# A change to a kernel

A Trainium2 kernel in raw Bass. Each change is traced through the code before it is run; then its result is given, and at the end why.

## The inputs

From the reference program:

~~~python
D_MODEL = 1024
BATCH = 1
SEQ = 256
DEPTH = 1
MEM_LEN = 256
EPS = 1e-6
D_FF = 2816
FFN_RES_WEIGHT = 0.5
CONV_A_WIDTH = D_MODEL
CONV_A_K = 3
SSM_D_INNER = 2 * D_MODEL
SSM_HEAD_DIM = 64
SSM_HEADS = SSM_D_INNER // SSM_HEAD_DIM
SSM_GROUPS = 4
SSM_STATE = 128
SSM_CONV_K = 4
SSM_CHUNK = 128
SSM_CONV_CH = SSM_D_INNER + 2 * SSM_GROUPS * SSM_STATE
XATTN_HEADS = 4
XATTN_HEAD_DIM = D_MODEL // XATTN_HEADS
XATTN_SCALE = 1.0 / math.sqrt(XATTN_HEAD_DIM)
IN_SIZES = (CONV_A_WIDTH, CONV_A_WIDTH, CONV_A_WIDTH,
            SSM_D_INNER, SSM_CONV_CH, SSM_HEADS,
            D_MODEL, D_MODEL)
D_IN_PROJ = sum(IN_SIZES)
IN_SPLITS = tuple(int(v) for v in np.cumsum(IN_SIZES)[:-1])
DEPTH_2 = 2
N_A_LAYERS = DEPTH_2 // 2
N_B_LAYERS = DEPTH_2 - N_A_LAYERS
GDN_HEADS = 6
GDN_DK = 128
GDN_DV = 128
GDN_QK_W = GDN_HEADS * GDN_DK
GDN_V_W = GDN_HEADS * GDN_DV
CONV_K = 4
CHUNK = 64
SWA_HEADS = 12
SWA_KV_HEADS = 2
SWA_DH = 64
SWA_GROUP = SWA_HEADS // SWA_KV_HEADS
def setup_inputs(seed=0):
    out = dict(first_inputs(seed))
    for name, value in second_inputs(seed + 1).items():
        if name != "x":
            out[name + "_2"] = value
    return out
def setup_inputs(seed=0):
    import zlib
    import numpy as np
    out = dict(_drawn_inputs(seed))
    spreads = {}
    factors = {'ffn1_norm': 3.738,
     'ssm_conv_b': 3.065,
     'ssm_d': 6.445,
     'ssm_norm': 4.315,
     'xattn_norm': 8.0,
     'mem_norm': 8.0,
     'ffn2_norm': 6.115,
     'ln_mix_2': 3.074,
     'ln_ffn_2': 2.882,
     'ln_mem_2': 8.0,
     'gdn_norm_2': 5.333,
     'swa_sinks_2': 43.401,
     'ln_kv_2': 8.0}
    for name, (base, spread) in spreads.items():
        noise = np.random.default_rng([zlib.crc32(name.encode()), seed]).standard_normal(out[name].shape)
        drawn = base * np.exp(spread * noise) if base else spread * noise
        out[name] = jnp.asarray(drawn.astype(out[name].dtype))
    for name, factor in factors.items():
        out[name] = (out[name] * factor).astype(out[name].dtype)
    return out
~~~

## The kernel

This version passes the check below. Parts that the changes do not touch are left out, as marked.

~~~python
from contextlib import ExitStack
import numpy as np
import concourse.bass as bass
from concourse import mybir
F32 = mybir.dt.float32
F32R = mybir.dt.float32r
I32 = mybir.dt.int32
ALU = mybir.AluOpType
ACT = mybir.ActivationFunctionType
AX = mybir.AxisListType
P = 128
S = 256
D = 1024
KT = D // P
# ... lines 15 to 18 left out
PLAN = [
    ("ffn0_up", 22), ("ffn0_down", 11),
    ("short_cv", 8), ("short_b", 4), ("short_out", 4), ("gate_a", 4),
    ("xbc", 12), ("dt", 1), ("z", 8), ("gate_b", 4),
    ("mem_k", 4), ("mem_v", 4), ("ssm_out", 8), ("mix", 4),
    ("xq", 4), ("xo", 4), ("ffn1_up", 22), ("ffn1_down", 11),
    ("mem2k", 2), ("mem2v", 2), ("qkv", 9), ("ba", 1), ("gz", 3), ("mq0", 1), ("wo0", 4),
# ... lines 26 to 33 left out
ORDER = [
    ("ffn0_up", 22, "pair"), ("ffn0_down", 11, "acc"),
    ("gate_a", 4, "pair"), ("short_cv", 8, "row"), ("short_b", 4, "row"), ("short_out", 4, "pair"),
    ("dt", 1, "row"), ("xbc", 12, "row"), ("z", 8, "pair"), ("gate_b", 4, "pair"),
    ("ssm_out", 8, "acc"), ("mem_k", 4, "row"), ("mix", 4, "proj"), ("mem_v", 4, "pair"),
    ("xq", 4, "row"), ("xo", 4, "proj"), ("ffn1_up", 22, "pair"), ("ffn1_down", 11, "acc"),
    ("mem2k", 2, "row"), ("mem2v", 2, "pair"), ("ba", 1, "row"), ("qkv", 9, "row"),
# ... lines 41 to 44 left out
NUM = {name: n for name, n, _ in ORDER}
KIND = {name: kind for name, _, kind in ORDER}
PIECES, P0, G0, A0 = [], {}, {}, {}
# ... lines 48 to 94 left out
         "ln_mix_a", "ln_ffn_a", "ln_kv_2", "ln_mix_b", "ln_ffn_b", "ln_final_2"]
PC = {}
_p = 0
for _name, _n in [(g, 8) for g in GAINS] + [
        ("conv_a", 24), ("ssm_conv", 96), ("ssm_conv_b", 24), ("ssm_d", 16), ("ssm_norm", 16),
        ("dt_bias", 1), ("a_log", 1), ("gdn_conv", 72), ("gdn_norm", 1), ("gdn_dt_bias", 1),
        ("gdn_a_log", 1), ("sinks", 12), ("inv_freq", 1), ("eps", 1)]:
    PC[_name] = _p
    _p += _n
NPAR = _p
UPDATES = ["ffn0_down", "mix", "xo", "ffn1_down", "final", "wo0", "ffn2_down", "wo1", "ffn3_down"]
NORM = {
    "mix": ("ffn0_down", "mix_norm"), "xattn": ("mix", "xattn_norm"), "ffn1": ("xo", "ffn2_norm"),
    "final": ("ffn1_down", "final_norm"), "mix_a": ("final", "ln_mix_a"), "ffn2": ("wo0", "ln_ffn_a"),
    "kv": ("ffn2_down", "ln_kv_2"), "ffn3": ("wo1", "ln_ffn_b"), "out": ("ffn3_down", "ln_final_2"),
}
STAT = {"ffn0": 0}
for _i, _name in enumerate(NORM):
# ... lines 113 to 119 stand in the diff
    if name in WIDE:
        return [2 * r % 4, 2 * r % 4 + 1]
    if name.startswith("ffn"):
        return [2 - j % 3]
    if name in ("mq1", "q1") and r < G0["q1"] + 3:
        return [(G0["mq1"] + (r - G0["mq1"]) % 2) % 4]
    return [4] if (name, j) == ("gz", 2) else [r % 4]
def freed_for(r, b):
    return max([e + 1 for e in range(r) if b in banks_of(e)], default=0)
DONE0 = {"short_b": 0, "xbc": 4, "qkv": 16}
S0 = {}
_s = 0
for _name, _n, _kind in ORDER:
    S0[_name] = _s
    _s += _n // 2 if _kind == "pair" else 0
XN = {n: i for i, n in enumerate(["mix", "xattn", "mix_a", "kv", "out"])}
def build(nc, x_in, mem_in, mem2_in, pos_in, w_in, par_in, ident_in, ones_in, tri_in, lvl_in, rope_in,
          band_in, out):
    ctx = ExitStack()
    with ctx:
# ... lines 140 to 148 left out
        u_both = place("u_both", [P, KT, 2, S], F32R, 72)
        u_hi, u_lo = u_both[:, :, 0, :], u_both[:, :, 1, :]
# ... lines 151 to 153 left out
        WB = HB + 44
# ... lines 155 to 183 left out
        xbc = place("xbc", [P, 24, S], F32, WB)
# ... lines 185 to 202 left out
        qkv = place("qkv", [P, 18, S], F32, WB)
# ... lines 204 to 248 left out
        bank = [ctx.enter_context(nc.psum_tensor(f"bank{i}", [P, 2, S], F32)) for i in range(8)]
# ... lines 250 to 259 left out
        hi_made, split_done, piece_done, row_free = sem("hi_made"), sem("split_done"), sem("piece_done"), sem("row_free")
        unit_done, unit_free = sem("unit_done"), sem("unit_free")
# ... lines 262 to 264 left out
        for s in ("loaded_x0", "loaded_x1", "loaded_par", "loaded_const", "loaded_mem", "loaded_mem2", "loaded_lvl", "loaded_pos", "loaded_band",
                  "still_set", "first_low", "ffn_act", "ffn_t", "ffn_hi", "ffn_lo", "short_act", "short_cv", "conv_tap", "conv_first", "conv_act", "short_hi",
                  "row_done", "short_lo", "row_step", "scratch", "bc_landed0", "bc_landed1", "seg", "seg_exp", "decay", "skip_diag", "y_mm", "y_gated",
# ... lines 268 to 273 left out
        W = sems
        def bank_of(u):
            return bank[5 + u % 3]
        def done(stage, n=None):
            return P0[stage] + 2 * (NUM[stage] if n is None else n)
# ... lines 279 to 300 left out
        def sum_bank(stage):
            return bank_of(U0["bacols"] + 2) if stage == "qkv" else bank[4]
# ... lines 303 to 342 left out
        def _(sp):
            for q, (c, h) in enumerate(PIECES):
# ... lines 345 to 351 left out
                if q >= RAW:
                    sp.wait_ge(piece_done, q - RAW + 1)
# ... lines 354 to 402 left out
        def _(pe):
            mm = nc.tensor.matmul
            def row_stage(name, hi, lo, ready=None, tiles=2, sub=None, halves=(0, 1)):
                j0, n = sub or (0, NUM[name])
                for j in range(j0, j0 + n):
                    b = row_bank(G0[name] + j)
                    if name == "q1" and j:
                        pe.wait_ge(row_free, G0[name] + j - 1)
                    elif freed_for(G0[name] + j, banks_of(G0[name] + j)[0]):
                        pe.wait_ge(row_free, freed_for(G0[name] + j, banks_of(G0[name] + j)[0]))
                    for h in halves:
                        q = P0[name] + 2 * j + h
                        pe.wait_ge(split_done, q + 1)
                        for t in range(tiles):
                            for k in range(4):
                                if ready and j == j0 and t == 0:
                                    ready(4 * h + k)
                                a = slice(k * S + t * P, k * S + t * P + P)
                                w1, w0, kt = w_hi[:, q % HI, a], w_lo[:, q % RAW, a], 4 * h + k
                                first, last = h == 0 and t == 0 and k == 0, h == 1 and t == tiles - 1 and k == 3
                                mm(b[:, t, :], w1, hi[:, kt, :], start=first, stop=False, skip_group_check=True)
                                mm(b[:, t, :], w1, lo[:, kt, :], start=False, stop=False, skip_group_check=True)
                                m = mm(b[:, t, :], w0, hi[:, kt, :], start=False, stop=last, skip_group_check=True)
                        m.then_inc(piece_done, 1)
            def wide_stage(name, both, ready=None, sub=None):
                j0, n = sub or (0, NUM[name])
                for j in range(j0, j0 + n):
                    r = G0[name] + j
                    for h in range(2):
                        q = P0[name] + 2 * j + h
                        pe.wait_ge(split_done, q + 1)
                        for t in range(2):
                            b = tile_bank(r, t)
                            if h == 0 and freed_for(r, banks_of(r)[t]):
                                pe.wait_ge(row_free, freed_for(r, banks_of(r)[t]))
                            for k in range(4):
                                if ready and j == j0 and t == 0:
                                    ready(4 * h + k)
                                a, kt = slice(k * S + t * P, k * S + t * P + P), 4 * h + k
                                mm(b[:], w_hi[:, q % HI, a], both[:, kt, :, :], start=kt == 0, stop=False, skip_group_check=True)
                                m = mm(b[:, 0, :], w_lo[:, q % RAW, a], both[:, kt, 0, :], start=False, stop=kt == KT - 1, skip_group_check=True)
                        m.then_inc(piece_done, 1)
            def nat_piece(name, j, h, b, hi, lo, between=None, ready=None):
# ... lines 446 to 457 left out
                m.then_inc(piece_done, 1)
# ... lines 459 to 470 left out
            def pair_stage(name, hi, lo, ready=None, between=None, sub=None):
                for p, h in sub or [(p, h) for p in range(NUM[name] // 2) for h in range(2)]:
                    q = P0[name] + 4 * p + 2 * h
                    pe.wait_ge(split_done, q + 2)
                    for s in range(2):
# ... lines 476 to 479 left out
                        if s:
                            m.then_inc(piece_done, 2)
# ... lines 482 to 485 left out
            def acc_stage(name, ready, first=None, halfway=None, at=None, lead=0, between=None, tail=2):
                n = 2 * NUM[name]
# ... lines 488 to 502 left out
                for q in range(n - tail):
# ... lines 504 to 511 left out
                    m.then_inc(piece_done, 1)
# ... lines 513 to 521 left out
                for q in range(n - tail, n - 2):
                    part(q, 1, 0)
                    part(q, 1, 1).then_inc(piece_done, 1)
# ... lines 525 to 530 left out
                part(n - 2, 1, 1).then_inc(piece_done, 1)
                part(n - 1, 1, 1).then_inc(piece_done, 1)
            def proj_stage(name, hi, lo, ready, halfway=None, pairs=(0, 1)):
                for p in pairs:
                    for h, s in ((0, 0), (0, 1), (1, 0), (1, 1)) if p == 0 else ((0, 0), (1, 0), (0, 1), (1, 1)):
# ... lines 536 to 539 left out
                        if s:
                            m.then_inc(piece_done, 2)
# ... lines 542 to 545 left out
            def first_pair(name, hi, lo, kts, ready):
                for kt in kts:
# ... lines 548 to 559 left out
                    if kt in (3, 5):
                        m.then_inc(piece_done, 2)
# ... lines 562 to 592 left out
            def ffn(f, between, ready, before_down=None, halfway=None, late=None):
# ... lines 594 to 596 left out
                for j in range(11):
# ... lines 598 to 604 left out
                    for h, s in parts if f or j else parts[2:]:
# ... lines 606 to 610 left out
                        m = half_pair(bank[FB[r % 3]], u_hi, u_lo, s, q, ready if j == 0 else None)
                        if s:
                            m.then_inc(piece_done, 2)
# ... lines 614 to 671 left out
            def first_piece(c, ready):
                for k in range(4):
# ... lines 674 to 680 left out
                    for s in range(2):
                        b, a = bank[FB[s]][:, c, :], slice(s * P, s * P + P)
                        mm(b, u_hi[:, k, a], w_hi[:, c, w], start=k == 0 and c == 0, stop=False, skip_group_check=True)
                        mm(b, u_hi[:, k, a], w_lo[:, c, w], start=False, stop=False, skip_group_check=True)
                        m = mm(b, u_lo[:, k, a], w_hi[:, c, w], start=False, stop=False, skip_group_check=True)
                m.then_inc(piece_done, 1)
# ... lines 687 to 699 left out
            for s in range(2):
                for h in range(2):
                    q = P0["gate_a"] + 2 * h
                    pe.wait_ge(split_done, q + 2)
                    m = half_pair(bank[(g + s) % 4], u_hi, u_lo, s, q, mix_ready)
                    if s:
                        m.then_inc(piece_done, 2)
                    elif h:
                        m.then_inc(s0_done, 1)
            pair_stage("gate_a", u_hi, u_lo, sub=[(1, 0), (1, 1)])
            wide_stage("short_cv", u_both)
            wide_stage("short_b", u_both)
            pair_stage("short_out", h_hi, h_lo, lambda s, kt: pe.wait_ge(W["short_lo"], kt // 2 + 1))
            row_stage("dt", u_hi, u_lo, tiles=1)
            def x_turn(i):
                pe.wait_ge(W["conv_act"], 2 * i + 2)
                for c in range(2):
                    b = start_unit(U0["xn"] + 2 * i + c)
                    for t in range(4):
# ... lines 719 to 725 stand in the diff
                    for c in range(2):
                        nc.tensor.transpose(b[:, 0, 32 * c:32 * c + 32], rows[6][0:32, c * P:c * P + P], ident[0:32, 0:32])
                        m = nc.tensor.transpose(b[:, 0, 64 + 32 * c:96 + 32 * c], rows[7][0:32, c * P:c * P + P], ident[0:32, 0:32])
                    m.then_inc(unit_done, 1)
                elif 7 <= j < 11:
                    x_turn(j - 7)
            def half(name, p, h):
                pair_stage(name, u_hi, u_lo, sub=[(p, h)])
            def y_heads(hg):
                g = hg // 2
                if hg == 0:
                    pe.wait_ge(unit_free, U0["xatt"])
                if hg % 2 == 0 and g >= 2:
                    pe.wait_ge(W["y_lo"], 2 * g - 2)
                pe.wait_ge(W["decay"], hg + 1)
                pe.wait_ge(W["skip_diag"], hg + 1)
                for hh in range(4):
                    o = slice(256 * (hg % 2) + 64 * hh, 256 * (hg % 2) + 64 * hh + 64)
                    b0, b1, d = flat(y_bank(g, 0)), flat(y_bank(g, 1)), dec[hg % 3]
# ... lines 745 to 754 left out
                for t in range(2):
                    for c in range(2):
                        o = slice(256 * (hg % 2) + P * t, 256 * (hg % 2) + P * t + P)
                        m = mm(flat(y_bank(g, c))[:, o], xbc[:, 2 * hg + t, c * P:c * P + P], diag_d[:, 2 * hg + t, :], start=False,
# ... lines 759 to 768 left out
            def scores(g):
                b = start_unit(U0["cb"] + g)
                mm(b[:, 0, :], xbc[:, 16 + g, 0:P], xbc[:, 20 + g, :], start=True, stop=True)
                mm(b[:, 1, 0:P], xbc[:, 16 + g, P:S], xbc[:, 20 + g, P:S], start=True, stop=True).then_inc(unit_done, 1)
# ... lines 773 to 806 left out
            acc_stage("ssm_out", lambda q: pe.wait_ge(W["y_lo"], 8 if q >= 12 else 6), None, lambda: merged_turn(0),
                      (8, lambda: mem_sum(0, sq_mem, tile_bank(G0["mem_k"] + 1, 1))), 5, lambda: y_turn(3))
            wide_stage("mem_k", mm_both, lambda kt: pe.wait_ge(mem_lo, kt // 2 + 1), sub=(0, 1))
            merged_turn(1)
            pe.wait_ge(m_sd, 1)
            for j in range(1, 4):
                wide_stage("mem_k", mm_both, sub=(j, 1))
            proj_stage("mix", u_hi, u_lo, lambda s, kt: pe.wait_ge(W["m_lo"], 2 * s + kt // 4 + 1))
            pair_stage("mem_v", mm_hi, mm_lo, sub=[(0, 0), (0, 1)])
            turn("xattn", 0, xn)
            pair_stage("mem_v", mm_hi, mm_lo, sub=[(1, 0)])
            turn("xattn", 1, xn)
            pair_stage("mem_v", mm_hi, mm_lo, sub=[(1, 1)])
            wide_stage("xq", u_both, both_ready("xattn"))
            pe.wait_ge(row_free, G0["xq"] + 4)
            run(attention("xatt", lambda i: [q_t[:, 2 * i + d, :] for d in range(2)], lambda i: [k_t[:, 2 * i + d, :] for d in range(2)],
                      lambda i, mc, t: v_n[:, mc, i * S + t * P:i * S + t * P + P], pr_x, pt_x))
            proj_stage("xo", h_hi, h_lo, lambda s, kt: pe.wait_ge(unit_free, out_unit("xatt", kt // 2) + 1),
                       lambda: turn("ffn1", 0))
            def gain_and_mem2():
                for n in range(2):
                    b = start_unit(U0["gfin"] + n)
                    pe.wait_ge(W["gain_diag"], 1)
                    for k in range(4):
                        m = mm(quads(b)[:, k, :], ones[:], gdiag[:, 4 * n + k, :], start=k == 0, stop=k == 3, skip_group_check=True)
                    m.then_inc(unit_done, 1)
                mem_sum(1, sq_main, bank[NB])
            def banks_read():
                pe.wait_ge(unit_free, U0["bacols"])
                pe.wait_ge(m_sd, 2)
            ffn(1, lambda s: turn("ffn1", 1) if s == 0 else None, split_ready("ffn1"), banks_read, late=gain_and_mem2)
            wide_stage("mem2k", um_both, lambda kt: pe.wait_ge(mem_lo, 4 + kt // 2 + 1))
            turn("mix_a", 0, xn)
            pair_stage("mem2v", um_hi, um_lo, sub=[(0, 0)])
            turn("mix_a", 1, xn)
# ... lines 842 to 848 stand in the diff
                    n = j - 5
                    pe.wait_ge(W["gl_sq"], n + 4)
                    for t in range(2):
                        r = 2 * n + t
                        for g in range(2):
                            m = mm(bank[NB][32 * g:32 * g + 32, 0, :], ones_at[:, 37 - r:69 - r], l2sq[(n + 3 * g) % 4][:, t, :],
                                   start=r == 0, stop=r == 5)
                    m.then_inc(W["gl_sum"], 1)
            def spread(stage, n, rows_):
                b = start_unit(U0[stage] + n)
                for t in range(2):
                    m = mm(b[:, t, :], pick[:, (0 if stage == "gc" else 6) + 2 * n + t, :], rows_[:], start=True, stop=True)
                m.then_inc(unit_done, 1)
            b = start_unit(U0["bacols"])
            pe.wait_ge(W["g_step"], len(GDN_STEPS))
            for c in range(2):
                m = nc.tensor.transpose(b[:, 0, 64 * c:64 * c + 38], grow[6][0:38, c * P:c * P + P], ident[0:38, 0:38])
            m.then_inc(unit_done, 1)
            pe.wait_ge(W["picks"], 3)
            spread("gc", 0, grow[6])
            spread("gc", 1, grow[6])
            row_stage("mq0", u_hi, u_lo, halves=(0,))
            pe.wait_ge(W["gl_rs"], 2)
            spread("gc", 2, grow[6])
            b = start_unit(U0["lcols"])
            for c in range(2):
                m = nc.tensor.transpose(b[:, 0, 64 * c:64 * c + 38], lrow[0:38, c * P:c * P + P], ident[0:38, 0:38])
            m.then_inc(unit_done, 1)
            spread("kb", 0, brow)
            row_stage("mq0", u_hi, u_lo, halves=(1,))
            spread("kb", 1, brow)
            spread("kb", 2, brow)
            def gate(j, h):
                g = G0["gz"] + j
                if h == 0:
                    pe.wait_ge(row_free, freed_for(g, banks_of(g)[0]))
                nat_piece("gz", j, h, bank[g % 4 if j < 2 else NB], u_hi, u_lo)
            def extra(kind, n):
                b = bank[EXTRA_BANK[kind, n]]
                if (kind, n) == LAST_EXTRAS[0]:
                    pe.wait_ge(W["vb_made"], 4)
                    pe.wait_ge(W["ex_free"], 1)
                if kind == "vb":
# ... lines 892 to 894 left out
                    for h in range(3):
                        m = nc.tensor.transpose(quads(b)[:, h, :], qkv[:, 12 + h0 + h, c * P:c * P + P], ident[:])
                else:
                    mm(b[:, 0, :], qkv[:, 6 + n, 0:P], qkv[:, n, :], start=True, stop=True)
                    m = mm(b[:, 1, 0:P], qkv[:, 6 + n, P:S], qkv[:, n, P:S], start=True, stop=True)
# ... lines 900 to 933 left out
            for h in range(6):
# ... lines 935 to 937 left out
                mm(b[:, 0, :], qkv[:, 6 + h, 0:P], kb[:, h, :], start=True, stop=True)
                mm(b[:, 1, 0:P], qkv[:, 6 + h, P:S], kb[:, h, P:S], start=True, stop=True).then_inc(unit_done, 1)
# ... lines 940 to 1005 left out
            def half_tiles(s, kts):
                for kt in kts:
# ... lines 1008 to 1013 left out
                    mm(b, u_hi[:, kt, a], w_hi[:, q % HI:q % HI + 2, c], start=first, stop=False)
                    mm(b, u_hi[:, kt, a], w_lo[:, q % RAW:q % RAW + 2, c], start=False, stop=False)
                    m = mm(b, u_lo[:, kt, a], w_hi[:, q % HI:q % HI + 2, c], start=False, stop=last)
                    if last and s == 0:
                        m.then_inc(acc_part, 1)
                    if s and kt in (3, 5):
                        m.then_inc(piece_done, 2)
# ... lines 1021 to 1047 left out
            proj_stage("wo0", u_hi, u_lo, None, lambda: turn("ffn2", 0), pairs=(1,))
# ... lines 1049 to 1051 left out
            for s in range(2):
                if s:
                    turn("kv", 1, xn)
                for kt in range(KT):
# ... lines 1056 to 1060 left out
                    if s and kt % 4 == 3:
                        m.then_inc(piece_done, 1)
            row_stage("kv_k", h_hi, h_lo)
# ... lines 1064 to 1118 left out
            row_stage("mq1", u_hi, u_lo)
            rotate(0)
            row_stage("q1", u_hi, u_lo, sub=(0, 1))
# ... lines 1122 to 1124 left out
            row_stage("q1", u_hi, u_lo, sub=(1, 1), halves=(0,))
            rotate(1)
            turns(0)
            row_stage("q1", u_hi, u_lo, sub=(1, 1), halves=(1,))
            turns(1)
            turns(2)
            row_stage("q1", u_hi, u_lo, sub=(2, 1), halves=(0,))
# ... lines 1132 to 1136 left out
            row_stage("q1", u_hi, u_lo, sub=(2, 1), halves=(1,))
# ... lines 1138 to 1166 left out
        def _(act):
            fn = nc.scalar.activation
            def col(name, i=0, p0=0, p1=P):
                return par[p0:p1, PC[name] + i:PC[name] + i + 1]
            def load(dst, src, s):
                act.dma_start(dst, src).then_inc(W[s], 16)
            load(par[:], par_in, "loaded_par")
            fed = [0]
            def feed(n):
                for q in range(fed[0], min(n, NPIECE)):
                    act.wait_ge(raw_landed[q % RAW], 16 * (q // RAW) + 16)
                    if q >= HI:
                        act.wait_ge(piece_done, q - HI + 1)
# ... lines 1180 to 1191 left out
            def root(name, s=None):
                a = slice(0, 2) if s is None else slice(s, s + 1)
                act.wait_ge(n_sq, 2 * STAT[name] + (2 if s is None else s + 1))
                fn(stat_of(name, "root")[:, a], stat_of(name, "sum")[:, a], ACT.Sqrt, bias=col("eps"), scale=1.0 / D).then_inc(n_sd, 2 if s is None else 1)
            def normalised(name, s):
                act.wait_ge(n_rs, 2 * STAT[name] + s + 1)
                for k4 in range(2):
                    a = slice(512 * k4, 512 * k4 + 512)
                    fn(xn[:, s, a], x[:, s, a], ACT.Identity, scale=stat_of(name, "rstd")[:, s:s + 1]).then_inc(n_xn, 1)
            def hi_part(name, s, gain, dst=u_hi, turn=None, fed_to=None):
                for kt in range(KT):
# ... lines 1203 to 1208 left out
                    fn(dst[:, kt, s * P:s * P + P], turned(turn or name, s, kt), ACT.Identity, scale=col(gain, kt)).then_inc(n_hi, 1)
# ... lines 1210 to 1213 left out
            def mem_root(k, r, b):
                act.wait_ge(m_sum, k + 1)
                fn(r[:], b[:, 0, :], ACT.Sqrt, bias=col("eps"), scale=P / D).then_inc(m_sd, 1)
            def mem_hi_part(k, sq, dst):
                for q in range(4):
                    act.wait_ge(m_t, 4 * k + q + 1)
                    fn(dst[:, 2 * q:2 * q + 2, :], sq[:, 2 * q:2 * q + 2, :], ACT.Copy).then_inc(mem_hi, 1)
# ... lines 1221 to 1223 left out
            def ffn(f, early, before_down=None, beside=None):
                name, norm = f"ffn{f}_up", f"ffn{f}"
                def gate(j, s):
                    r = 2 * j + s
                    if s:
                        act.wait_ge(piece_done, done(name, 2 * j + 2))
# ... lines 1230 to 1233 left out
                    fn(act_g[j % 2][:, s, :], bank[FB[r % 3]][:, 0, :], ACT.Silu,
                       scale=stat_of(norm, "rstd")[:, s:s + 1]).then_inc(W["ffn_act"], 1)
# ... lines 1236 to 1259 left out
                else:
                    after(d + 16)
                    feed(d + 24)
                    fn(warm[:, f:f + 1], col("eps"), ACT.Sqrt)
            def attention(stage, scale, probs):
                heads, per, h0 = HEADS[stage], PER[stage], HEAD0[stage]
                def out_hi(o):
# ... lines 1267 to 1270 left out
                    else:
                        i = fn(u_hi[:, out_tile(stage, o), :], b[:, 0, :], ACT.Copy)
                    i.then_inc(W["at_hi"], 1)
                done_ = 0
                for i, kind in enumerate(heads):
                    act.wait_ge(W["at_max"], h0 + i + 1)
                    for c in range(2):
                        m = fn(probs[i % 4][:, c, :], bank[i % 4][:, c, :], ACT.Exp, bias=stat(1, i)[:, c:c + 1], scale=scale,
                               accum_out=stat(2, i)[:, c:c + 1])
                        if kind == "s":
                            m = fn(stat(3, i)[:, c:c + 1], col("sinks", i - 4), ACT.Exp, bias=stat(1, i)[:, c:c + 1])
# ... lines 1282 to 1291 left out
            for kt in range(KT):
                if kt % 4 == 0:
                    act.wait_ge(W[f"loaded_x{kt // 4}"], 16)
                fn(u_hi[:, kt, :], xf[:, kt, :], ACT.Identity, scale=col("ffn1_norm", kt)).then_inc(n_hi, 2)
# ... lines 1296 to 1318 left out
            for p in range(2):
                a = P0["gate_a"] + 4 * p
                after(a + 1)
                for s in range(2):
                    if s:
                        act.wait_ge(piece_done, a + 4)
                    else:
                        act.wait_ge(s0_done, S0["gate_a"] + p + 1)
                    fn(y_a[:, s, 512 * p:512 * p + 512], flat(bank[(G0["gate_a"] + 2 * p + s) % 4]), ACT.Sigmoid).then_inc(row_free, 1)
                after(a + 3)
            for j in range(4):
                g, a = G0["short_cv"] + 2 * j, P0["short_cv"] + 4 * j
                after(a)
                after(a + 2)
            for j in range(4):
                after(P0["short_b"] + 2 * j)
                act.wait_ge(W["row_done"], DONE0["short_b"] + j + 1)
                fn(h_hi[:, 2 * j:2 * j + 2, :], cc[:, 2 * j:2 * j + 2, :], ACT.Copy).then_inc(W["short_hi"], 1)
            for p in range(2):
                after(P0["short_out"] + 4 * p)
                after(P0["short_out"] + 4 * p + 2)
            def conv(stage, wname, bname, dst, k, n, then=lambda j: None):
# ... lines 1341 to 1356 stand in the diff
                        first(j)
                    if j >= 1:
                        second(j - 1)
                    then(j)
            def bc_load(hg):
                src = acs_dram[4 * hg:4 * hg + 4, :].rearrange("h s -> (h s)").rearrange("(o n) -> o n", o=1)
                act.dma_start(bc[hg % 2][:].rearrange("p h s -> p (h s)"), src.to_broadcast([P, 4 * S])).then_inc(W[f"bc_landed{hg % 2}"], 16)
            def beside(j):
                r, steps = rows, ROW_STEPS
                if j == 1:
                    chain(act, W["row_step"], steps, "exp", lambda: fn(r[2][0:32, :], r[1][0:32, :], ACT.Exp, scale=-1.0))
                if j == 2:
                    chain(act, W["row_step"], steps, "ln", lambda: fn(r[3][0:32, :], r[1][0:32, :], ACT.Ln))
                if j == 7:
                    act.wait_ge(W["row_step"], len(ROW_STEPS))
                    act.dma_start(acs_dram, rows[7][0:32, :]).then_inc(W["scratch"], 16)
                if j == 9:
                    act.wait_ge(W["scratch"], 16)
                    bc_load(0)
# ... lines 1376 to 1378 left out
            chain(act, W["row_step"], ROW_STEPS, "alog", lambda: fn(rows[5][0:32, 0:1], col("a_log", 0, 0, 32), ACT.Exp))
            conv("xbc", "ssm_conv", "ssm_conv_b", xbc, 4, 12, beside)
            def evict(name, p, dst):
                for s in range(2):
                    if s:
                        act.wait_ge(piece_done, P0[name] + 4 * p + 4)
                    else:
                        act.wait_ge(s0_done, S0[name] + p + 1)
                    i = fn(dst[:, s, 512 * p:512 * p + 512], flat(bank[(G0[name] + 2 * p + s) % 4]), ACT.Tanh, scale=0.5)
# ... lines 1388 to 1391 left out
            def decays(hg):
# ... lines 1393 to 1396 left out
                for hh in range(4):
                    fn(d[:, hh, P:S], bc[hg % 2][:, hh, P:S], ACT.Exp, bias=cols[:, 2, 4 * hg + hh:4 * hg + hh + 1], scale=-1.0)
# ... lines 1399 to 1404 left out
            def skip(hg):
                for t in (2 * hg, 2 * hg + 1):
                    m = fn(diag_d[:, t, :], ident[:], ACT.Identity, scale=col("ssm_d", t))
# ... lines 1408 to 1413 left out
            def y_hi(g):
                for c in range(2):
                    act.wait_ge(W["y_t"], 2 * g + c + 1)
                    for t in range(4):
                        m = fn(h_hi[:, 4 * g + t, c * P:c * P + P], quads(y_bank(g, c))[:, t, :], ACT.Identity, scale=col("ssm_norm", 4 * g + t))
# ... lines 1419 to 1457 left out
            mem_root(0, rs, tile_bank(G0["mem_k"] + 1, 1))
# ... lines 1459 to 1461 left out
            def merged_hi(s):
                for d in range(2):
                    i = 2 * s + d
                    act.wait_ge(W["mg_t"], i + 1)
                    fn(four(u_hi, d, s), quads(bank[4 + i]), ACT.Copy).then_inc(W["m_hi"], 1)
# ... lines 1467 to 1469 left out
            after(P0["mem_k"] + 7)
# ... lines 1471 to 1492 left out
            def mem2_sums(j):
                if j == 5:
                    mem_squares(1, sq_main)
                if j == 10:
                    for n in range(2):
                        act.wait_ge(unit_done, U0["gfin"] + n + 1)
                        fn(gfin[:, 512 * n:512 * n + 512], flat(bank_of(U0["gfin"] + n)), ACT.Copy, scale=float(P)).then_inc(unit_free, 1)
# ... lines 1500 to 1504 left out
            after(P0["mem2k"] - 1)
# ... lines 1506 to 1508 left out
            after(P0["mem2k"])
# ... lines 1510 to 1512 left out
            after(P0["mem2k"] + 1)
            after(P0["mem2k"] + 3)
# ... lines 1515 to 1519 left out
            def l2(j):
                r, steps = grow, GDN_STEPS
                if j == 1:
                    chain(act, W["g_step"], steps, "exp", lambda: fn(r[2][0:6, :], r[1][0:6, :], ACT.Exp, scale=-1.0))
                if j == 2:
                    chain(act, W["g_step"], steps, "ln", lambda: fn(r[3][0:6, :], r[1][0:6, :], ACT.Ln))
                if j == 5:
                    chain(act, W["g_step"], steps, "bexp", lambda: fn(r[6][32:38, :], r[4][32:38, :], ACT.Exp, scale=-1.0))
                n = j - 1
                if 0 <= n < 6:
# ... lines 1530 to 1532 left out
                    fn(l2sq[n % 4][:], qkv[:, 2 * n:2 * n + 2, :], ACT.Square).then_inc(W["gl_sq"], 1)
                if j == 7:
                    act.wait_ge(W["gl_sum"], 3)
                    fn(lrow[0:38, :], bank[NB][0:38, 0, :], ACT.Sqrt, bias=col("eps", 0, 0, 38)).then_inc(W["gl_root"], 1)
            after(P0["ba"] - 1)
            act.wait_ge(row_free, G0["ba"] + 1)
            chain(act, W["g_step"], GDN_STEPS, "alog", lambda: fn(grow[5][0:6, 0:1], col("gdn_a_log", 0, 0, 6), ACT.Exp))
            conv("qkv", "gdn_conv", None, qkv, 4, 9, l2)
            def gate(j):
                act.wait_ge(piece_done, done("gz", j + 1))
# ... lines 1543 to 1551 left out
            def memory_exp(i):
                act.wait_ge(W["at_max"], HEAD0["matt0"] + i + 1)
                for c in range(2):
                    m = fn(pr_m[i][:, c, :], memory_bank(i)[:, c, :], ACT.Exp, bias=stat(1, i)[:, c:c + 1], scale=0.125,
                           accum_out=stat(2, i)[:, c:c + 1])
                m.then_inc(W["at_exp"], 1)
            def memory_hi(o):
                u = tail_unit(f"O{o}")
                act.wait_ge(unit_done, u + 1)
                fn(u_hi[:, 6 + o, :], bank_of(u)[:, 0, :], ACT.Copy).then_inc(W["at_hi"], 1)
            for n in range(4):
                c, h0, b = n // 2, 3 * (n % 2), quads(bank[EXTRA_BANK["vb", n]])
                act.wait_ge(W["ex_done"], n + 1)
                for h in range(3):
                    at_beta = 64 * c + 32 + h0 + h
                    m = fn(vb[:, c, h0 + h, :], b[:, h, :], ACT.Copy, scale=cols[:].rearrange("p a h -> p (a h)")[:, at_beta:at_beta + 1])
# ... lines 1568 to 1586 left out
            def o_hi(n):
                u, c, g = tail_unit(f"N{n}"), n // 2, n % 2
                act.wait_ge(unit_done, u + 1)
                fn(u_hi[:, 3 * g:3 * g + 3, c * P:c * P + P], quads(bank_of(u), 3), ACT.Identity, scale=col("gdn_norm")).then_inc(W["go_hi"], 1)
# ... lines 1591 to 1639 left out
            def normalise(i):
                act.wait_ge(W["at_rec"], i + 1)
                for c in range(2):
                    p = pr[i % 4][:, c, 0:P if i >= 4 and c == 0 else S]
                    m = fn(p, p, ACT.Identity, scale=stat(5, i)[:, c:c + 1])
# ... lines 1645 to 1650 left out
            for i in range(16):
# ... lines 1652 to 1654 left out
                for c in range(2):
                    n = P if i >= 4 and c == 0 else S
                    m = fn(pr[i % 4][:, c, 0:n], score_banks[i % 3][:, c, 0:n], ACT.Exp, bias=stat(1, i)[:, c:c + 1], scale=0.125,
                           accum_out=stat(2, i)[:, c:c + 1])
                if i >= 4:
                    m = fn(stat(3, i), stat(1, i), ACT.Exp, bias=col("sinks", i - 4))
# ... lines 1661 to 1677 left out
            def out_part(s, kts):
                for kt in kts:
                    if kt % 4 == 0:
                        act.wait_ge(n_t, 4 * TURN["out"] + 2 * s + kt // 4 + 1)
                    fn(out_t[:, kt, s * P:s * P + P], turned("out", s, kt), ACT.Identity, scale=col("ln_final_2", kt)).then_inc(W["out_made"], 1)
# ... lines 1683 to 1691 left out
        def _(dve):
            v = nc.vector
            def col(name, i=0, p0=0, p1=P):
                return par[p0:p1, PC[name] + i:PC[name] + i + 1]
# ... lines 1696 to 1699 left out
            def lo_part(name, s, gain, hi=u_hi, lo=u_lo, turn=None):
                turn = turn or name
                a = slice(s * P, s * P + P)
                for kt in range(KT):
                    if kt % 4 == 0:
                        dve.wait_ge(n_hi, 16 * SPL[name] + 8 * s + kt + 4)
                    v.scalar_tensor_tensor(out=lo[:, kt, a], in0=turned(turn, s, kt), scalar=col(gain, kt), in1=hi[:, kt, a].bitcast(F32),
                                           op0=ALU.mult, op1=ALU.subtract).then_inc(n_lo, 1)
            def add(change, s, d, scale=1.0):
                name, k = change, UPDATES.index(change)
                if KIND[name] == "proj":
                    if s:
                        dve.wait_ge(piece_done, P0[name] + 4 * d + 4)
                    else:
                        dve.wait_ge(acc_part, A0[name] + d + 1)
                elif s and d:
                    dve.wait_ge(piece_done, done(name))
# ... lines 1717 to 1720 left out
                v.scalar_tensor_tensor(out=x[:, s, a], in0=flat(b), scalar=scale, in1=x[:, s, a],
# ... lines 1722 to 1736 left out
                        dve.wait_ge(W["ffn_act"], 22 * f + 2 * j + s + 1)
                        v.scalar_tensor_tensor(out=hid[j % 2][:, s, :], in0=bank[FB[(2 * j + s) % 3]][:, 1, :],
                                               scalar=stat_of(norm, "rstd")[:, s:s + 1], in1=act_g[j % 2][:, s, :],
                                               op0=ALU.mult, op1=ALU.mult).then_inc(row_free, 1)
                if before_down:
                    before_down()
                hid_lo(f, 10)
            def summed(stage, j, out):
                for t in range(2):
                    m = v.tensor_reduce(out[:, t, :], tile_bank(G0[stage] + j, t)[:].rearrange("p a c -> p c a"), AX.X, ALU.add)
                m.then_inc(row_free, 1)
            def sum_rows(stage, dst, j0=0, n=None):
                for j in range(j0, n if n is not None else NUM[stage]):
                    dve.wait_ge(piece_done, done(stage, j + 1))
                    summed(stage, j, dst(j))
            def copy_rows(stage, dst, j0=0, n=None):
                for j in range(j0, n if n is not None else NUM[stage]):
                    dve.wait_ge(piece_done, done(stage, j + 1))
                    v.tensor_copy(dst(j), bank[(G0[stage] + j) % 4][:]).then_inc(row_free, 1)
# ... lines 1756 to 1763 stand in the diff
                        for t in range(2):
                            i = 2 * j + t
# ... lines 1766 to 1772 stand in the diff
                    then(j)
                return cnt
            def row_chain(s, steps, r, n, dt, total, sign=-1.0):
                def do(name, make):
                    chain(dve, s, steps, name, make)
                q = [t[0:n, :] for t in r]
                do("abs", lambda: v.scalar_tensor_tensor(out=q[1], in0=q[0], scalar=-1.0, in1=q[0], op0=ALU.mult, op1=ALU.max))
                yield
                do("one", lambda: v.tensor_scalar(q[1], q[2], 1.0, None, ALU.add))
                yield
                do("den", lambda: v.tensor_scalar(q[4], q[1], -1.0, 1e-30, ALU.add, ALU.max))
                yield
                do("rec", lambda: v.reciprocal(q[4], q[4]))
                yield
                do("ratio", lambda: v.tensor_tensor(q[4], q[4], q[2], ALU.mult))
                yield
                do("log1p", lambda: v.tensor_tensor(q[3], q[3], q[4], ALU.mult))
                yield
# ... lines 1791 to 1802 left out
            def mem_norm(k, gain, sq, r, hi, lo):
# ... lines 1804 to 1807 left out
                for q in range(4):
                    for t in (2 * q, 2 * q + 1):
                        m = v.scalar_tensor_tensor(out=sq[:, t, :], in0=mem_t[:, t, :], scalar=col(gain, t), in1=r[:],
# ... lines 1811 to 1828 left out
            def attention(stage, scale, probs, pt):
                heads, per, h0 = HEADS[stage], PER[stage], HEAD0[stage]
                seq = att_seq(len(heads), per)
                def row_max(i):
# ... lines 1833 to 1835 left out
                    if heads[i] == "s":
                        v.tensor_scalar(stat(1, i), stat(0, i), small[:, 44 + i:45 + i], -scale, ALU.max, ALU.mult).then_inc(W["at_max"], 1)
                    else:
                        v.tensor_scalar(stat(1, i), stat(0, i), -scale, None, ALU.mult).then_inc(W["at_max"], 1)
# ... lines 1840 to 1848 left out
                def evacuate(n):
# ... lines 1850 to 1855 left out
                    else:
# ... lines 1857 to 1859 left out
                        else:
                            t = out_tile(stage, i)
                            hi, lo, o = u_hi[:, t, :], u_lo[:, t, :], b[:, 0, :]
# ... lines 1863 to 1881 left out
            for kt in range(KT):
                dve.wait_ge(n_hi, 2 * kt + 2)
                v.scalar_tensor_tensor(out=u_lo[:, kt, :], in0=xf[:, kt, :], scalar=col("ffn1_norm", kt), in1=u_hi[:, kt, :].bitcast(F32),
# ... lines 1885 to 1900 left out
            dve.wait_ge(row_free, G0["short_cv"])
            for j in range(4):
                g = G0["short_cv"] + 2 * j
                dve.wait_ge(piece_done, P0["short_cv"] + 4 * j + 2)
                summed("short_cv", 2 * j, ctmp[j % 2])
                dve.wait_ge(piece_done, P0["short_cv"] + 4 * j + 4)
                summed("short_cv", 2 * j + 1, sum_bank("short_cv"))
                dve.wait_ge(row_free, g + 2)
                v.tensor_tensor(cv[:, 2 * j:2 * j + 2, :], ctmp[j % 2][:], sum_bank("short_cv")[:], ALU.mult).then_inc(W["short_act"], 1)
                dve.wait_ge(W["short_act"], j + 1)
                for t in (2 * j, 2 * j + 1):
                    m = v.tensor_scalar(cc[:, t, :], cv[:, t, :], col("conv_a", 3 * t + 2), None, ALU.mult)
                m.then_inc(W["short_cv"], 1)
                for d in (1, 2):
                    dve.wait_ge(W["short_cv"], 3 * j + d)
                    for t in (2 * j, 2 * j + 1):
                        m = v.scalar_tensor_tensor(out=cc[:, t, d:S], in0=cv[:, t, 0:S - d], scalar=col("conv_a", 3 * t + 2 - d),
                                                   in1=cc[:, t, d:S], op0=ALU.mult, op1=ALU.add)
                    m.then_inc(W["short_cv"], 1)
            dve.wait_ge(W["short_cv"], 12)
            for j in range(4):
                a = slice(2 * j, 2 * j + 2)
                dve.wait_ge(piece_done, done("short_b", j + 1))
                summed("short_b", j, sum_bank("short_b"))
                dve.wait_ge(row_free, G0["short_b"] + j + 1)
                v.tensor_tensor(cc[:, a, :], cc[:, a, :], sum_bank("short_b")[:], ALU.mult).then_inc(W["row_done"], 1)
                dve.wait_ge(W["short_hi"], j + 1)
                v.tensor_tensor(h_lo[:, a, :], cc[:, a, :], h_hi[:, a, :].bitcast(F32), ALU.subtract).then_inc(W["short_lo"], 1)
            for p in range(2):
                for s in range(2):
                    if s:
                        dve.wait_ge(piece_done, P0["short_out"] + 4 * p + 4)
# ... lines 1933 to 1936 left out
            dve.wait_ge(piece_done, done("dt"))
            v.tensor_scalar(rows[0][0:32, :], bank[G0["dt"] % 4][0:32, 0, :], col("dt_bias", 0, 0, 32), None, ALU.add).then_inc(row_free, 1)
# ... lines 1939 to 1958 left out
            cnt = taps("xbc", "ssm_conv", xbc, 4, 12, 0, beside)
# ... lines 1960 to 1990 left out
            def y_lo(g):
                for c in range(2):
                    dve.wait_ge(W["y_hi"], 2 * g + c + 1)
                    a = slice(c * P, c * P + P)
                    for t in range(4):
                        m = v.scalar_tensor_tensor(out=h_lo[:, 4 * g + t, a], in0=quads(y_bank(g, c))[:, t, :], scalar=col("ssm_norm", 4 * g + t),
# ... lines 1997 to 2036 left out
            dve.wait_ge(row_free, G0["mem_k"])
            def merge(s, d):
                i = 2 * s + d
                dve.wait_ge(*((acc_part, A0["ssm_out"] + i + 1) if i < 3 else (piece_done, done("ssm_out"))))
# ... lines 2041 to 2044 left out
            def merged_lo(i):
                s, d = i // 2, i % 2
                dve.wait_ge(W["m_hi"], i + 1)
                v.tensor_tensor(four(u_lo, d, s), quads(bank[4 + i]), four(u_hi, d, s).bitcast(F32), ALU.subtract).then_inc(W["m_lo"], 1)
# ... lines 2049 to 2053 left out
            sum_rows("mem_k", lambda j: k_t[:, 2 * j:2 * j + 2, :], 0, 1)
            merged_lo(2)
            merged_lo(3)
            sum_rows("mem_k", lambda j: k_t[:, 2 * j:2 * j + 2, :], 1)
# ... lines 2058 to 2063 left out
            def values(p):
                for s in range(2):
                    if s:
                        dve.wait_ge(piece_done, P0["mem_v"] + 4 * p + 4)
# ... lines 2068 to 2074 left out
            sum_rows("xq", lambda j: q_t[:, 2 * j:2 * j + 2, :])
# ... lines 2076 to 2083 left out
            for kt in range(KT):
                m = v.tensor_scalar(gdiag[:, kt, :], ident[:], col("final_norm", kt), None, ALU.mult)
# ... lines 2086 to 2101 left out
            sum_rows("mem2k", lambda j: mk[j][:])
            lo_part("mix_a", 0, "ln_mix_a")
            for s in range(2):
                if s:
                    dve.wait_ge(piece_done, done("mem2v"))
# ... lines 2107 to 2114 left out
            dve.wait_ge(piece_done, done("ba"))
            chain(dve, W["g_step"], GDN_STEPS, "zero", lambda: v.memset(grow[6][:], 0.0))
            chain(dve, W["g_step"], GDN_STEPS, "bias",
                  lambda: v.tensor_scalar(grow[0][0:6, :], b[0:6, 0, :], col("gdn_dt_bias", 0, 0, 6), None, ALU.add))
# ... lines 2119 to 2145 left out
            taps("qkv", "gdn_conv", qkv, 4, 9, cnt, beside)
# ... lines 2147 to 2163 left out
            def scaled(stage, n):
# ... lines 2165 to 2167 left out
                v.tensor_tensor(kb[:, 2 * n:2 * n + 2, :], qkv[:, a, :], bank_of(u)[:], ALU.mult).then_inc(unit_free, 1)
# ... lines 2169 to 2212 left out
            def memory_lo(o):
                dve.wait_ge(W["at_hi"], OUT0["matt0"] + o + 1)
                v.tensor_tensor(u_lo[:, 6 + o, :], bank_of(tail_unit(f"O{o}"))[:, 0, :], u_hi[:, 6 + o, :].bitcast(F32),
# ... lines 2216 to 2246 left out
            def copied(stage, dst):
                for n in range(2):
                    u = U0[stage] + n
                    dve.wait_ge(unit_done, u + 1)
                    v.tensor_copy(dst[:, 3 * n:3 * n + 3, :], quads(bank_of(u), 3)).then_inc(unit_free, 1)
# ... lines 2252 to 2278 left out
            def o_lo(n):
# ... lines 2280 to 2282 left out
                v.scalar_tensor_tensor(out=u_lo[:, 3 * g:3 * g + 3, a], in0=quads(bank_of(u), 3), scalar=col("gdn_norm"),
                                       in1=u_hi[:, 3 * g:3 * g + 3, a].bitcast(F32), op0=ALU.mult, op1=ALU.subtract).then_inc(unit_free, 1)
# ... lines 2285 to 2310 left out
            def angles():
# ... lines 2312 to 2324 left out
                do(v.tensor_scalar(a1, a0, col("inv_freq"), None, ALU.mult))
# ... lines 2326 to 2348 left out
            dve.wait_ge(piece_done, P0["ffn2_down"] + 16)
# ... lines 2350 to 2361 left out
            dve.wait_ge(piece_done, done("kv_v"))
# ... lines 2363 to 2367 left out
            def rope(n):
                dve.wait_ge(piece_done, done("kv_k") if n == 0 else done("q1", n))
# ... lines 2370 to 2413 left out
            dve.wait_ge(piece_done, done("mq1"))
# ... lines 2415 to 2454 left out
            for kt in range(4, KT):
                v.tensor_scalar(out_t[:, kt, P:S], turned("out", 1, kt), col("ln_final_2", kt), None, ALU.mult).then_inc(W["out_rest"], 1)
# ... lines 2457 to 2553 left out
~~~

## The check

Each version is built for the chip and then run in the instruction-level simulator with its race detector on. The run must end, and the outputs must be finite and agree with the reference within bounds. A version can fail by a data race, a semaphore race, a deadlock, NaN or inf, wrong values, a read of memory that it has not written, or a refusal by the build. The simulator fills memory that was never written with NaN and refuses most reads of bytes that still belong to an earlier tile.

## Change 1, to the kernel above

~~~diff
--- before.py
+++ after.py
@@ -113,7 +113,7 @@
     STAT[_name] = _i + 1
 TURN = {n: i for i, n in enumerate([n for n in NORM if n != "final"])}
 SPL = {n: i for i, n in enumerate(["ffn0", "mix", "xattn", "ffn1", "mix_a", "ffn2", "kv", "mix_b", "ffn3"])}
-WIDE = ('short_cv', 'short_b', 'mem_k', 'xq', 'mem2k')
+WIDE = ('short_cv', 'short_b', 'xbc', 'mem_k', 'xq', 'mem2k', 'qkv')
 STAGE_OF = [name for name, n, kind in ORDER if kind not in ("acc", "proj") for _ in range(n)]
 def banks_of(r):
     name, j = STAGE_OF[r], r - G0[STAGE_OF[r]]
@@ -719,7 +719,7 @@
                         m = nc.tensor.transpose(quads(b)[:, t, :], xbc[:, 4 * i + t, c * P:c * P + P], ident[:])
                     m.then_inc(unit_done, 1)
             for j in range(12):
-                row_stage("xbc", u_hi, u_lo, sub=(j, 1))
+                wide_stage("xbc", u_both, sub=(j, 1))
                 if j == 6:
                     b = start_unit(U0["cols"])
                     pe.wait_ge(W["row_step"], len(ROW_STEPS))
@@ -842,7 +842,7 @@
             pair_stage("mem2v", um_hi, um_lo, sub=[(0, 1)])
             row_stage("ba", u_hi, u_lo, both_ready("mix_a"), tiles=1)
             for j in range(9):
-                row_stage("qkv", u_hi, u_lo, sub=(j, 1))
+                wide_stage("qkv", u_both, sub=(j, 1))
                 if j == 2:
                     pe.wait_ge(W["picks"], 2)
                 if 5 <= j < 8:
@@ -1341,16 +1341,16 @@
                 def first(j):
                     g = G0[stage] + j
                     after(P0[stage] + 2 * j)
-                    act.wait_ge(piece_done, done(stage, j + 1))
+                    act.wait_ge(row_free, G0[stage] + j + 1)
                     if j == 0:
                         act.wait_ge(row_free, G0[stage])
                     for t in range(2):
                         i = 2 * j + t
                         kw = {"bias": col(bname, i)} if bname else {}
-                        m = fn(dst[:, i, :], bank[g % 4][:, t, :], ACT.Identity, scale=col(wname, k * i + k - 1), **kw)
+                        m = fn(dst[:, i, :], sum_bank(stage)[:, t, :], ACT.Identity, scale=col(wname, k * i + k - 1), **kw)
                     m.then_inc(W["conv_first"], 1)
                 def second(j):
-                    act.wait_ge(row_free, G0[stage] + j + 1)
+                    act.wait_ge(W["row_done"], DONE0[stage] + j + 1)
                     fn(dst[:, 2 * j:2 * j + 2, :], dst[:, 2 * j:2 * j + 2, :], ACT.Silu).then_inc(W["conv_act"], 1)
                 for j in range(n + 1):
                     if j < n:
@@ -1756,8 +1756,12 @@
             def taps(stage, wname, dst, k, n, tap0, then=lambda j: None):
                 cnt = tap0
                 for j in range(n):
+                    dve.wait_ge(piece_done, done(stage, j + 1))
+                    if j:
+                        dve.wait_ge(W["row_done"], DONE0[stage] + j)
+                    summed(stage, j, sum_bank(stage))
                     dve.wait_ge(W["conv_first"], (0 if stage == "xbc" else 12) + j + 1)
-                    b = bank[(G0[stage] + j) % 4]
+                    b = sum_bank(stage)
                     for d in range(1, k):
                         if d > 1:
                             dve.wait_ge(W["conv_tap"], cnt)
@@ -1766,7 +1770,7 @@
                             m = v.scalar_tensor_tensor(out=dst[:, i, d:S], in0=b[:, t, 0:S - d], scalar=col(wname, k * i + k - 1 - d),
                                                        in1=dst[:, i, d:S], op0=ALU.mult, op1=ALU.add)
                             if d == k - 1 and t == 1:
-                                m.then_inc(row_free, 1)
+                                m.then_inc(W["row_done"], 1)
                             else:
                                 m.then_inc(W["conv_tap"], 1)
                                 cnt += 1
~~~

### Trace

1. Hunks in order.
- `WIDE` gains `xbc` and `qkv`: `banks_of`, `freed_for` and the PSUM banks of their rows change.
- PE `xbc` loop: `row_stage` becomes `wide_stage("xbc", u_both, sub=(j, 1))`.
- PE `qkv` loop: the same change.
- ACT `conv`: `first` waits on `row_free` and reads `sum_bank(stage)`; `second` waits on `row_done`.
- DVE `taps`: a `piece_done` wait, a `row_done` wait for j > 0, and `summed` into `sum_bank` are added; `b` becomes the sum bank.
- DVE last tap: increments `row_done` instead of `row_free`.

2. Row banks. With acc and proj stages excluded, `STAGE_OF` gives ffn0_up 0..21, gate_a 22..25, short_cv 26..33, short_b 34..37, short_out 38..41, dt 42, xbc 43..54, z from 55. Row 43 gives 86%4=2, so banks 2 and 3; row 44 gives 0 and 1; row 54 gives 0 and 1. Does row 43 overwrite dt, which sits in bank 42%4=2? `freed_for(43, 2)` is 43, and the dt `tensor_scalar` makes that increment. Bank 3 was last held by row 39, so 40 suffices. Row 45 waits for 44, supplied by `summed` of row 43. Closed.

3. The same for qkv: mem2k 101..102, mem2v 103..104, ba 105 (bank 1), qkv 106..114. Row 106 takes banks 0 and 1 and waits for 106 on bank 1, the ba release. Row 107 takes 2 and 3; row 114 takes 0 and 1. A following row in bank 3 would wait for 114, since row 113 held 2 and 3. The wait is derived from `banks_of`, so it follows the new map.

4. Arithmetic of the wide matmul. `both[:, kt, :, :]` has 2×256 moving columns, and 512 fp32 outputs fill one 2 KiB bank, which the Trainium skill's PSUM page allows. Half 0 holds w_hi·hi plus w_lo·hi and half 1 holds w_hi·lo; `start=kt == 0` clears the bank once per tile. `summed` adds the halves with `p a c -> p c a` over X. These are the three products of `row_stage`. `u_hi` and `u_lo` are views of `u_both`, so writers and bytes are the same. For qkv, `ba` has called `both_ready("mix_a")` for every kt earlier on PE. `piece_done` still rises once per h, so the weight slots are released as before.

5. Counts. `row_free` gets one increment per row, from `summed`, where the last tap gave it before. `row_done` gets 4 from short_b, then 12 (5..16), then 9 (17..25), matching `DONE0` of 0, 4, 16. `conv_tap` stays at five increments per row: six taps less the last. `conv_first` keeps offset 12 for qkv.

6. Protocol in `sum_bank`, j=0 of xbc. DVE waits for `piece_done` and sums rows into bank 4, raising `row_free` to 44. ACT waits `G0[stage] + j + 1` = 44, reads both halves and raises `conv_first` to 1. DVE waits for 1 and applies taps. The round trip also orders DVE's reads behind its own reduction. The last tap raises `row_done` to 5, and ACT `second(0)` waits for 5 before Silu.
At j=1, DVE waits for 5 before overwriting bank 4; ACT's earlier read is covered by `conv_first` 1. At j=11, ACT waits for row_free 55 and `second(11)` for row_done 16. No early increment can meet the row_free waits: z is released by `swish`, later on DVE.
ACT and DVE therefore never overlap in this bank.

7. Can the first sum overwrite something live? In bank 4, short_b's multiply reads it, then DVE waits `short_hi` 4, which follows `row_done` 4. That read is finished before xbc. For y_heads later, DVE's `decay` increment comes after the last tap. If y_bank includes bank 4, it is ordered.

8. The qkv sum bank is `bank_of(U0["bacols"] + 2)`, in 5..7, while `gl_sum` writes `bank[NB]`. The gz entry of `banks_of` puts NB at 4, so PE's norm sums do not collide. The bank's earlier unit is bacols−1; `banks_read` waits `unit_free` to `U0["bacols"]` before ffn1_down, and DVE reaches qkv through later piece_done values. Closed for entry.

9. Exit from that bank: could `spread("gc", 1)`, apparently unit bacols+2, write while DVE taps row j=8? PE first waits `g_step` to `len(GDN_STEPS)` and `picks` to 3. Whether the last of these follows tap 8 depends on `beside` and the code after `taps`, which are left out, as is `start_unit`. A wait of only u−2 releases would cover units before bacols alone. The printed lines leave this open without showing a fault.

10. Deadlock. ACT `first(j+1)` now needs DVE `summed(j+1)`, so a DVE `beside(j)` that waited for ACT `then(j+1)` would hang. ACT supplies exp at 1, ln at 2, bexp at 5 and the root at 7. PE at qkv j=5 waits `gl_sq` 4, given by ACT at j=4; j=6 waits 5 and j=7 waits 6, each one row earlier. ACT at 7 waits `gl_sum` 3, issued by PE after row 7's matmuls. These meet. The DVE step positions are left out, so the chain there is neither confirmed nor broken. PE's `row_step` wait at xbc j=6 needs DVE work of rows up to 4, and both versions already held DVE's row 7 behind piece_done.

11. PE refill: row 45 needs the sum of row 43, and that sum needs no later PE row. `x_turn(0)` after j=7 needs `conv_act` 2, available from rows 0 and 1. ACT's `after(P0[stage] + 2 * j)` still feeds pieces before its row wait. No cycle appears.

12. Legality. `tensor_reduce` has one PSUM input and a 4-byte PSUM output. The tap has one PSUM tensor input plus SBUF `dst`, within the limit of one PSUM input on VectorE.

13. Weighing: banks, counts, arithmetic and the ACT–DVE handshake all close. The riskiest access in the printed code is the reuse of the sum bank at j+1, closed by `dve.wait_ge(W["row_done"], DONE0[stage] + j)`. What remains is the qkv bank's handover to unit bacols+2 and the DVE step placement, both in left-out lines. The forecast is a pass.

Verdict before the run: it passes the check (chance of passing: 80 in 100).

### Result

The version failed with a data race.

~~~text
PsumBankConflict: PSUM bank conflict (core 0): PE WRITE(bank6) and the earlier DVE READ(bank6) both use PSUM bank 6, partitions 0-31, and nothing orders them: the earlier instruction is DVE instruction #634 and engine PE is only synchronized with DVE instructions through #622.
Prior Instruction I-14913 : DVE TensorScalarPtr out=[dt.float32@qkv_89_137_set+3842:[[4608, 128], [1, 254]]] in=[dt.float32@bank6_set+256:[[512, 128], [1, 254]], dt.float32@par_11_59_set+343:[[371, 128], [1, 1]], dt.float32@qkv_89_137_set+3842:[[4608, 128], [1, 254]]] op0=AluOpType.mult reverse0=False op1=AluOpType.add reverse1=False apply_transpose=False is_tensor_scalar_addr=False is_scalar_tensor_tensor=True is_tensor_tensor_scan=False negate_second_output=False  update:S[conv_tap]++1
Current Instruction I-7463 :  PE Matmult wait:S[unit_free]>=23 out=[dt.float32@bank6_set:[[512, 128], [1, 256]]] in=[dt.float32@grow_109_157_set:[[256, 128], [1, 256]], dt.float32@pick_112_160_set+256:[[1536, 128], [1, 128]]] start_tensor_calc=True stop_tensor_calc=True tile_size=(128, 128) tile_position=(0, 0) 
~~~

## Trying a fix

The message sets a PE matmul, which waits for `unit_free` 23 and reads `pick` at element 256, against DVE #634, which reads `bank6` at 256. Block 256/128 = 2 of `pick` is n=1, t=0 in `spread("gc", 1, grow[6])`. The DVE output `qkv` at 3842 = 15*256+2 is the tap of tile 15, row 7, d=2. PE is synchronized with DVE only through #622. Change 1 set `b = sum_bank(stage)` in `taps`, so bank 6 stays in use through row 8, while neither `start_unit` nor the waits on `g_step` and `picks` cover the taps. Trace step 9 had left this open. PE needs the last tap's `row_done`, 16+9 = 25, before this unit. A wait there leaves bacols and gc 0 free to run; another unit bank would be reused sooner.

~~~diff
--- before.py
+++ after.py
@@ -867,4 +867,5 @@
             pe.wait_ge(W["picks"], 3)
             spread("gc", 0, grow[6])
+            pe.wait_ge(W["row_done"], DONE0["qkv"] + NUM["qkv"])
             spread("gc", 1, grow[6])
             row_stage("mq0", u_hi, u_lo, halves=(0,))
~~~

The 25th `row_done` comes from the last tap of row 8, and that tap follows ACT's read through `conv_first`, so both readers of bank 6 precede the PE write. All qkv rows, the three `gl_sum` increments and bacols are issued before the wait. A deadlock remains possible if a left-out DVE `beside` waits for gc 1 or later PE work; that is unlikely. A second fault in the left-out extra or gate banks could also surface. A pass is likelier. Chance of passing: 82 in 100.

The patched version passed the check.

The run confirms that the wait orders the spread behind the taps, and that no deadlock or second fault follows in the simulator; the patched version was not run on a chip. It cures the fault: row 8 still uses this bank, so the 25th `row_done` is the earliest that suffices. While the sums stay in this bank, gc 1 has to follow the last tap in any case. As PE waits in queue order, mq0's first half, which does not use this bank, is held back as well. Issuing that half of mq0 ahead of the wait might avoid this; no run tried it.

## Why change 1 failed

The message and the Trainium skill's PSUM page decide the case: two engines in one bank and quadrant need a semaphore between them. Before the change the taps read banks 0 to 3, which the unit banks 5 to 7 never share.

The unit protocol cannot see the sum bank's use, because `taps` never raises `unit_free`. A chip could be harmed by a `PSUM_COLLISION`, or by taps reading sums already overwritten (not run).

The trace in hindsight. Step 9 asked exactly the right question, "could `spread("gc", 1)`, apparently unit bacols+2, write while DVE taps row j=8?", then left it open, and step 13 counted it towards a pass. The places of the last `g_step` and `picks` increments are indeed in left-out lines. The other semaphores on PE's path could have been followed.

`taps` raises only `conv_tap` and `row_done`, with `row_free` raised by `summed`. PE's `gl_sq` waits end at 6, the squares of row 5. Row 8's `freed_for` gives 113, the sum of row 6. That is likely the DVE instruction through which PE was synchronized: six taps of row 6, two reductions of row 7 and four of its taps count from there to the named read. In the failing version no printed PE wait names `row_done`. Step 5 listed these counts without asking which of them PE consumes after row 8.

Moving the last tap's increment to `row_done` also means that `row_free` no longer says the taps are finished.

Step 8 checked only the entry to the bank. Step 13's "handshake all close" holds for ACT and DVE, but PE is the bank's next user. Step 13 also named the wrong access as the riskiest: the reuse at j+1 is guarded by a printed wait, while PE's write after row 8 had none.

To carry over. When a change parks working sums in a PSUM bank owned by a rotating unit scheme, check that the bank's next user is ordered after the last access to those sums, by a wait of its own or through a chain of waits on other engines. A slot counter that the new use never increments does not order it when the count waited for can be reached before the last access of that use.
